# A change to a kernel

A Trainium2 kernel in raw Bass. Each change is traced through the code before it is run; then its result is given, and at the end why.

## The inputs

From the reference program:

~~~python
D_MODEL = 1024
BATCH = 1
SEQ = 256
DEPTH = 1
D_MIX = 2 * D_MODEL
EPS = 1e-6
NEG_INF = -1e30
ATT_WIDTH = D_MIX // 4
ATT_HEAD_DIM = 64
ATT_HEADS = ATT_WIDTH // ATT_HEAD_DIM
MOBA_BLOCK = 256
MOBA_TOPK = 3
MOBA_Q_CHUNK = 32
SSM_WIDTH = D_MIX // 2
SSM_HEAD_DIM = 64
SSM_HEADS = SSM_WIDTH // SSM_HEAD_DIM
SSM_GROUPS = 2
SSM_STATE = 128
SSM_CONV = 4
SSM_CHUNK = 128
SSM_CONV_DIM = SSM_WIDTH + 2 * SSM_GROUPS * SSM_STATE
MLSTM_WIDTH = D_MIX // 4
MLSTM_HEAD_DIM = 128
MLSTM_HEADS = MLSTM_WIDTH // MLSTM_HEAD_DIM
MLSTM_CONV = 4
MLSTM_CHUNK = 128
FFN_HIDDEN = 11 * D_MODEL // 4
FFN_CONV = 3
PROJ_SIZES = (ATT_WIDTH, ATT_WIDTH, ATT_WIDTH,
              SSM_WIDTH, SSM_CONV_DIM, SSM_HEADS,
              2 * MLSTM_WIDTH, MLSTM_WIDTH, MLSTM_WIDTH,
              MLSTM_HEADS, MLSTM_HEADS)
P_IN = sum(PROJ_SIZES)
kernel_name = "hybrid_moba_ssd_mlstm_convglu"
~~~

The reference program's inputs, by name, type and shape:

~~~text
x: float32 [1, 256, 1024]
norm1_w: float32 [1, 1024]
w_in: float32 [1, 1024, 6168]
q_norm_w: float32 [1, 64]
k_norm_w: float32 [1, 64]
ssm_conv_w: float32 [1, 4, 1536]
ssm_conv_b: float32 [1, 1536]
ssm_dt_bias: float32 [1, 16]
ssm_a_log: float32 [1, 16]
ssm_d: float32 [1, 16]
ssm_norm_w: float32 [1, 1024]
mlstm_conv_w: float32 [1, 4, 1024]
mlstm_conv_b: float32 [1, 1024]
mlstm_i_bias: float32 [1, 4]
mlstm_f_bias: float32 [1, 4]
mlstm_norm_w: float32 [1, 512]
w_out: float32 [1, 2048, 1024]
norm2_w: float32 [1, 1024]
ffn_w_up: float32 [1, 1024, 5632]
ffn_conv_w: float32 [1, 3, 2816]
ffn_conv_b: float32 [1, 2816]
ffn_w_down: float32 [1, 2816, 1024]
~~~

## The kernel

This version passes the check below. Parts that the changes do not touch are left out, as marked.

~~~python
from contextlib import ExitStack
import concourse.bass as bass
from concourse import mybir
F32 = mybir.dt.float32
F32R = mybir.dt.float32r
ACT = mybir.ActivationFunctionType
ALU = mybir.AluOpType
AX = mybir.AxisListType
P = 128
EPS = 1e-6
NEG = -1e30
def columns(D, SH):
# ... lines 13 to 25 left out
def build(nc, A, out):
    _, T, D = A["x"].shape
# ... lines 28 to 36 left out
    FC = FH // P
# ... lines 38 to 52 left out
    with ExitStack() as ctx:
# ... lines 54 to 65 left out
        hT_hi, hT_lo = hT[:, :, 0, :], hT[:, :, 1, :]
        mixT_hi = sb("mixT_hi", [P, 8, T], F32R)
        mixT_lo = sb("mixT_lo", [P, 8, T], F32R)
        xn = sb("xn", [P, NT, D])
        yT = xn[:, :, :].rearrange("p a n -> p (a n)").rearrange("p (c t) -> p c t", c=KD)
        stat = sb("stat", [P, 40])
        par = sb("par", [P, P + 4 * FC + 2 + 4 + KD])
        ident = sb("ident", [P, P])
        cmask = sb("cmask", [P, 384])
        ones = sb("ones", [P, P])
        gr = sb("gr", [P, 2, T])
        rbc = sb("rbc", [P, T])
        rdiag = sb("rdiag", [P, NT, P])
        expa = sb("expa", [16, 1])
        ld = sb("ld", [16, T])
        mrow = sb("mrow", [4, T])
        mstart = sb("mstart", [4, 1])
        cols = sb("cols", [P, 6 * 16 + 5 * 4])
        sums = sb("sums", [P, AH, 8])
        sums2 = sb("sums2", [P, 2, NT * AH])
        vaug = sb("vaug", [P, NT, MH, VA])
        mqkT = sb("mqkT", [P, 8, T])
        acc = sb("acc", [P, 2, 2, T])
        junk = acc[:, :, :, :].rearrange("p a b t -> p (a b t)")
        xbcT = sb("xbcT", [P, 12, T])
        qkT = xbcT
        v_att = xbcT[:, 8:12, :].rearrange("p c t -> p (c t)").rearrange("p (c n) -> p c n", c=NT)
        so_b = sb("so_b", [P, 1024])
        so = so_b[:, :].rearrange("p (c n) -> p c n", c=NT)
        rows24 = so_b[0:96, 0:T]
        seg_b = sb("seg_b", [P, 2048])
        seg = seg_b[:, :].rearrange("p (a h c l) -> p a c h l", a=2, c=NT, h=4)
        w24 = seg_b[:, 2 * P:2 * P + KD * 48].rearrange("p (q n) -> p q n", n=16)
        pick = seg_b[0:96, 0:68]
        xdt_b = sb("xdt_b", [P, 2048])
# ... lines 101 to 110 stand in the diff
        ktok = xw_b[:, 0:512].rearrange("p (h e) -> p h e", h=MH)
        Cst = xw_b[:, 512:512 + MH * VA].rearrange("p (h e) -> p h e", h=MH)
        EL = xw_b[:, 0:1024].rearrange("p (c l) -> p c l", c=KD)
        Wm_b = sb("Wm_b", [P, NT * MH * VA])
        Wm = Wm_b[:, 0:1024].rearrange("p (h c t) -> p h c t", h=MH, c=NT)
        w24_b = mixT_hi[:, :, :].rearrange("p c t -> p (c t)")[:, 0:KD * 96]
        w24_both = w24_b.rearrange("p (k n) -> p k n", k=KD)
        w24hi, w24lo = (w24_b.rearrange("p (q h n) -> p q h n", h=2, n=16)[:, :, h, :] for h in range(2))
        nu = Wm_b[:, :].rearrange("p (c h e) -> p c h e", c=NT, h=MH)
        st_b = sb("st_b", [P, 1024])
        Sst = st_b[:, :].rearrange("p (g n) -> p g n", g=NG)
        sw = st_b[:, :].rearrange("p (c h t) -> p c h t", c=NT, h=MH)
        low = st_b[:, :].rearrange("p (h j t) -> p h j t", h=2, j=2)
        gv = mqkT[:, 0:4, :].rearrange("p (h j) t -> p h j t", h=2)
        cb_b = sb("cb_b", [P, 512])
        cbT = cb_b[:, :].rearrange("p (g c l) -> p g c l", g=NG, c=NT)
        glu = cb_b[:, :].rearrange("p (i t) -> p i t", i=2)
        pr = [cb_b[:, 0:384], xw_b[:, 0:384], sz_b[:, 1024:1408], sz_b[:, 1536:1920], seg_b[:, 0:384],
              cb_b[:, 0:384], xw_b[:, 0:384], seg_b[:, 384:768]]
        btok = sb("btok", [P, NG, P])
        gT_hi = mixT_hi[:, 0:4, :].rearrange("p (a i) t -> p a i t", a=2)
        gT_lo = mixT_lo[:, 0:4, :].rearrange("p (a i) t -> p a i t", a=2)
        pj = [ctx.enter_context(nc.psum_tensor(f"pj{i}", [P, 1024], F32)) for i in range(2)]
        mx = [ctx.enter_context(nc.psum_tensor(f"mx{i}", [P, 1024], F32)) for i in range(2)]
        bank = [mx[0][:, 0:512], mx[0][:, 512:1024], mx[1][:, 0:512], mx[1][:, 512:1024]]
        def turned_home(c):
            return bank[c][:, 0:T] if c < 4 else pj[1][:, (c - 4) * T:(c - 3) * T]
        four_low, four = (m[:, :].rearrange("p (b x) -> p b x", b=2)[:, :, 0:2 * VA]
                          .rearrange("p b (h e) -> p b h e", e=VA)[:, :, :, 0:P + 1] for m in mx)
        def home2(c):
            return bank[c % 4][:, c // 4 * T:(c // 4 + 1) * T]
        y_home = (bank[2], bank[1], bank[2], bank[3])
        def four_of(ap):
            return ap.rearrange("p (b h) e -> p b h e", b=2)[:, :, :, 0:P + 1]
        C_DT, C_LD, C_DTE = (0, 16), (32, 48), 80
        C_G, C_ENM, C_WI = (96, 100), (104, 108), 112
# ... lines 147 to 151 left out
        names = """x_in0 x_in1 par_in w24_in consts wdma0 wdma1 wdma2 hi_done lo_done lo_pool unit_done
            w0_in0 w0_in1 w0_in2 w0_first w0_hi w0_lo w1_hi w1_lo ssq0_left ssq0_right ssq1_left ssq1_right root_inv diag0 diag1 rt1 xn_first xn_second hT_ps hi_T lo_T w24_hi w24_lo small_ps rows_copied pick_ready rows_ps
            rows_abs rows_e rows_v rows_l expa_r rows_mx rows_kept mb_spread ldb_even ldb_odd rows_ex rows_sc cols_ps cols_ready
# ... lines 155 to 209 left out
        def ffn_steps(eng, step):
            step(0, 0, first=True)
            with eng.Fori(0, (FJ - 3) // 2) as m:
                step(m * 2 + 1, 1)
                step(m * 2 + 2, 0)
            step(FJ - 2, (FJ - 2) % 2, last=True)
        def lo_ready(eng, u):
# ... lines 217 to 220 left out
            elif isinstance(u, int) and u in POOL_UNITS:
                eng.wait_ge(s.lo_pool, POOL_UNITS.index(u) + 1)
# ... lines 223 to 229 left out
        def _(sp):
# ... lines 231 to 233 left out
            def keep_rows():
                sp.wait_ge(s.rows_mx, 1)
                sp.dma_start(ld_rows.ap().rearrange("o (r t) -> (o r) t", t=T), ld[:, :]).then_inc(s.rows_kept, 16)
                sp.dma_start(m_rows_d.ap().rearrange("o (r t) -> (o r) t", t=T), mrow[:, :]).then_inc(s.rows_kept, 16)
# ... lines 238 to 253 left out
            sp.dma_start(x_sb[:, 1, :], A["x"][0, P:T, :]).then_inc(s.x_in1, 16)
            sp.dma_start(w_b[:, 0:KD + 512], A["w0a"][:, :]).then_inc(s.w0_in0, 16)
            sp.dma_start(w_b[:, KD + 512:KD + 1024], A["w0b"][:, :]).then_inc(s.w0_in1, 16)
            sp.dma_start(w_b[:, KD + 1024:KD + 2048], A["w0c"][:, :]).then_inc(s.w0_in2, 16)
            sp.dma_start(w24, A["w24"].rearrange("p (q n) -> p q n", n=16)).then_inc(s.w24_in, 16)
            for u in range(1, U_OUT):
                slot_free(u)
                sp.dma_start(wraw[:, u % NR, :], in_unit(u)).then_inc(wdma[u % NR], 16)
                if u == 1:
                    sp.dma_start(par[:, :], A["par"][:, :]).then_inc(s.par_in, 16)
                for job, args in rows_jobs.get(u, []):
                    job(*args)
            for i in range(len(OUT_PAIRS)):
                slot_free(U_OUT + i)
                sp.dma_start(wraw[:, (U_OUT + i) % NR, :], out_unit(i)).then_inc(wdma[(U_OUT + i) % NR], 16)
            def load_up(u, slot, j, half):
                slot_free(u)
                sp.dma_start(wraw[:, slot, :], up_unit(j, half)).then_inc(wdma[slot], 16)
            def load_down(u, slot, j):
                slot_free(u)
                sp.dma_start(wraw[:, slot, :], down_unit(j)).then_inc(wdma[slot], 16)
            for half in range(2):
                load_up(U_FFN + half, (U_FFN + half) % NR, 0, half)
            for half in range(2):
                load_up(step_unit(0, half), step_slot(half), 1, half)
            load_down(step_unit(0, 2), step_slot(2), 0)
            with sp.Fori(0, FJ - 2) as m:
                for half in range(2):
                    load_up(step_unit(m + 1, half), step_slot(half), m + 2, half)
                load_down(step_unit(m + 1, 2), step_slot(2), m + 1)
            load_down(step_unit(FJ - 1, 0), step_slot(0), FJ - 1)
            sp.wait_ge(s.res_ready, 2)
            sp.dma_start(out[0, 0:P, :], x_sb[:, 0, :]).then_inc(s.out_done, 16)
            for k in (2, 3, 4):
                t, at, n = TAIL[k]
# ... lines 289 to 295 stand in the diff
            def const(ins):
                n[0] += 1
                ins.then_inc(s.consts, 1)
                pool.wait_ge(s.consts, n[0])
            const(pool.memset(ones[:, :], 1.0))
            const(pool.memset(x_pad[:, :, D:D + 1], (EPS * D) ** 0.5))
            const(pool.memset(ident[:, :], 0.0))
            const(pool.affine_select(out=ident[:, :], in_=ident[:, :], compare_op=ALU.not_equal, fill=1.0, base=0,
                                     pattern=[[-1, P]], channel_multiplier=1))
            const(pool.memset(vaug[:, :, :, P:VA], 1.0))
            const(pool.memset(cmask[:, :], 0.0))
            const(pool.affine_select(out=cmask[:, 0:P], in_=cmask[:, 0:P], compare_op=ALU.is_ge, fill=NEG, base=0,
                                     pattern=[[-1, P]], channel_multiplier=1))
# ... lines 309 to 314 stand in the diff
            pool.wait_ge(s.w24_hi, 1)
            pool.wait_ge(s.w0_lo, 4)
            nc.gpsimd.tensor_tensor(w24lo, w24, w24hi.bitcast(F32), ALU.subtract).then_inc(s.w24_lo, 1)
            def split(u):
                pool.wait_ge(s.hi_done, hi_count(u))
                nc.gpsimd.tensor_tensor(wlo[:, u % NR, :], wraw[:, u % NR, :], whi[:, u % NR, :].bitcast(F32),
# ... lines 321 to 328 stand in the diff
            pool.wait_ge(s.w_exp, MH * NT)
            wv = Wm_b[:, 0:1024].rearrange("p (a t) -> p a t", t=P)
            pool.affine_select(out=wv, in_=wv, compare_op=ALU.is_ge, fill=0.0, base=0,
                               pattern=[[0, MH * NT], [1, P]], channel_multiplier=-1).then_inc(s.w_sel, 1)
            for u in POOL_UNITS:
                if 10 <= u < 13:
                    split(u)
            for j in range(4):
                pool.wait_ge(s.seg_exp, 4 * NT * (j + 1))
                gv = seg_b[:, (j % 2) * 1024:(j % 2 + 1) * 1024].rearrange("p (a l) -> p a l", l=P)
                pool.affine_select(out=gv, in_=gv, compare_op=ALU.is_ge, fill=0.0, base=0,
                                   pattern=[[0, 8], [1, P]], channel_multiplier=-1).then_inc(s.seg_masked, 1)
            for u in POOL_UNITS:
                if u >= 13:
                    split(u)
        @block.scalar
        def _(act):
            def split(u, slot=None, count=None):
                if slot is None:
                    slot, count = u % NR, landed(u)
                act.wait_ge(wdma[slot], count)
                if not isinstance(u, int) or u >= NR:
                    act.wait_ge(s.unit_done, u - NR + 1)
                nc.scalar.copy(whi[:, slot, :], wraw[:, slot, :]).then_inc(s.hi_done, 1)
            def row_norm(ready, ssq, ms, rt, col, between=None):
                for t in range(NT):
                    if t and between:
                        split(between)
                    act.wait_ge(*ready[t])
                    nc.scalar.activation(junk, x_sb[:, t, :], ACT.Square,
                                         accum_out=stat[:, col + t:col + t + 1]).then_inc(ssq, 1)
                    act.wait_ge(ms, t + 1)
                    r = stat[:, col + 2 + t:col + 3 + t]
                    nc.scalar.activation(r, r, ACT.Sqrt).then_inc(rt, 1)
            def transposed_hi(ps_sem, hi_sem, dst, pcol, banks, only=None):
                for b in range(banks) if only is None else [only]:
                    act.wait_ge(ps_sem, b + 1)
                    for i in range(2):
                        c = 2 * b + i
                        nc.scalar.activation(dst[:, c, :], bank[b][:, i * T:(i + 1) * T], ACT.Copy,
                                             scale=par[:, pcol + c:pcol + c + 1]).then_inc(hi_sem, 1)
# ... lines 370 to 372 left out
                c = (g - 3 if g >= 3 else g) * 4 + 2 * b + i
                return (p_mcw + 8 * tap + c, p_mcb + c) if g >= 3 else (p_scw + 12 * tap + c, p_scb + c)
            def conv_low(u):
                act.wait_ge(s.unit_done, u + 1)
                if u >= 4:
                    act.wait_ge(s.conv_sum, u - 3)
                nc.scalar.copy(conv_half(u), part_of(conv_home(u), 1)).then_inc(s.conv_low, 1)
            def conv_base(g, b):
                if g:
                    act.wait_ge(s.conv_sum, 2 * g + b - 1)
                    act.wait_ge(s.conv_act, 2 * g + b - 1)
                else:
                    group_computed(g)
                for i in range(2):
                    w, bias = conv_params(g, b, i, 3)
                    nc.scalar.activation(acc[:, b, i, :], conv_block(g, b, i), ACT.Identity,
                                         bias=par[:, bias:bias + 1], scale=par[:, w:w + 1]).then_inc(s.conv_base, 1)
            def conv_act(g, b):
                act.wait_ge(s.conv_done, 2 * g + b + 1)
                c = (g - 3 if g >= 3 else g) * 4 + 2 * b
                nc.scalar.activation((mqkT if g >= 3 else xbcT)[:, c:c + 2, :], acc[:, b, :, :], ACT.Silu).then_inc(s.conv_act, 1)
            def rows_copy():
                act.wait_ge(s.small_ps, 1)
                nc.scalar.copy(rows24, bank[0][0:96, 0:T]).then_inc(s.rows_copied, 1)
            def rows_table():
                nc.scalar.preload_act_table_set("natural_log_exp_and_others")
            def silu_table():
                nc.scalar.preload_act_table(ACT.Silu)
            def rows_softplus():
                act.wait_ge(s.par_in, 16)
                act.wait_ge(s.rows_abs, 1)
                nc.scalar.activation(r_e, r_e, ACT.Exp, scale=-1.0).then_inc(s.rows_e, 1)
                nc.scalar.activation(expa[:, :], bias3[0:16, 3:4], ACT.Exp).then_inc(s.expa_r, 1)
                act.wait_ge(s.rows_v, 1)
                nc.scalar.activation(r_l, r_v, ACT.Ln).then_inc(s.rows_l, 1)
# ... lines 408 to 418 stand in the diff
                                             bias=cols[:, C_G[c] + h:C_G[c] + h + 1]).then_inc(s.w_exp, 1)
            def bc_copy():
                act.wait_ge(s.bc_ps, 2)
                nc.scalar.copy(cb_b[:, :], bank[0]).then_inc(s.bc_copied, 1)
                nc.scalar.copy(btok[:, :, :].rearrange("p g n -> p (g n)"), bank[1][:, 0:NG * P]).then_inc(s.bc_copied, 1)
            def st_copy():
                act.wait_ge(s.st_ps, 1)
                nc.scalar.copy(st_b[:, :], mx[1][:, :]).then_inc(s.st_copied, 1)
            def el_exp():
                act.wait_ge(s.el_spread, 32)
                nc.scalar.activation(xw_b[:, 0:1024], xw_b[:, 0:1024], ACT.Exp).then_inc(s.el_ready, 1)
            def seg_exp(j):
                act.wait_ge((s.ldb_even, s.ldb_odd)[j % 2], 16 * (j // 2 + 1))
                for c in range(NT):
                    for h in range(4):
                        nc.scalar.activation(seg[:, j % 2, c, h, :], seg[:, j % 2, c, h, :], ACT.Exp,
                                             bias=cols[:, C_LD[c] + 4 * j + h:C_LD[c] + 4 * j + h + 1]).then_inc(s.seg_exp, 1)
            def mv_copy():
                group_computed(G_MV)
                nc.scalar.copy(vaug[:, :, :, 0:P],
                               pj[G_MV % 2][:, :].rearrange("p (c h d) -> p c h d", c=NT, h=MH)).then_inc(s.mv_ready, 1)
            def cst_copy():
                act.wait_ge(s.cst_ps, 1)
                nc.scalar.copy(four_of(Cst), four_low).then_inc(s.cst_copied, 1)
            def nu0_copy():
                act.wait_ge(s.num0_ps, 1)
                nc.scalar.copy(four_of(nu[:, 0, :, :]), four).then_inc(s.nu_part, 1)
            def qk_square(g):
                group_computed(g)
                nc.scalar.activation(qk_rows[:, g - G_AQ, :], pj[g % 2][:, :], ACT.Square).then_inc(s.qk_sq, 1)
            def qk_root(i):
                act.wait_ge(s.qk_ms, i + 1)
                r = sums2[:, i, :]
                nc.scalar.activation(r, r, ACT.Sqrt).then_inc(s.qk_rt, 1)
            def qk_evac(i):
                act.wait_ge(s.qkT_ps, i + 1)
                nc.scalar.activation(qkT[:, 4 * i:4 * i + 4, :], mx[0][:, :].rearrange("p (c t) -> p c t", c=4), ACT.Copy,
                                     scale=par[:, p_qn + i:p_qn + i + 1]).then_inc(s.qk_normed, 1)
            def av_copy():
                group_computed(G_AV)
                nc.scalar.copy(v_att, pj[G_AV % 2][:, :].rearrange("p (c n) -> p c n", c=NT)).then_inc(s.av_ready, 1)
# ... lines 460 to 464 left out
            def exp_table():
                nc.scalar.preload_act_table(ACT.Exp)
            def z_low(i):
                act.wait_ge(s.unit_done, U_Z + i + 1)
                nc.scalar.copy(szT[:, 2 * i:2 * i + 2, :], high(i % 2, 1)).then_inc(s.z_low, 1)
# ... lines 470 to 472 left out
            def p_exp(h):
                act.wait_ge(s.p_masked, h + 1)
                for t, (a, b) in enumerate(((0, P), (P, 384))):
                    nc.scalar.activation(pr[h][:, a:b], pr[h][:, a:b], ACT.Exp, scale=SCALE_A,
                                         bias=sums[:, h, 2 + t:3 + t], accum_out=sums[:, h, 4 + t:5 + t]).then_inc(s.p_exp, 1)
            def pT_copy(h):
# ... lines 479 to 481 left out
                nc.scalar.copy(pT[:, h % 4, :], turned_p(h)).then_inc(s.pT_copied, 1)
            def att_hi(r):
                act.wait_ge(s.o_ps, 2 * r + 2)
                nc.scalar.copy(mixT_hi[:, r, :], out_home(r)).then_inc(s.att_hi, 1)
# ... lines 486 to 494 left out
            def y_hi(g):
                for c in range(4 * g, 4 * g + 4):
                    nc.scalar.activation(hT_hi[:, c, :], yT[:, c, :], ACT.Copy, scale=par[:, p_sn + c:p_sn + c + 1]).then_inc(s.ssmT_hi, 1)
# ... lines 498 to 588 left out
            def piece_hi(u, k):
# ... lines 590 to 593 left out
                cs = slice(k * 512, (k + 1) * 512)
                nc.scalar.copy(whi[:, u, cs], wraw[:, u, cs]).then_inc((s.w0_hi, s.w1_hi)[u], 1)
            def h_hi(c):
                act.wait_ge(s.hT_ps, c + 1 if c < 4 else KD)
                nc.scalar.activation(hT_hi[:, c, :], turned_home(c), ACT.Copy, scale=n1[:, c:c + 1]).then_inc(s.hi_T, 1)
            nc.scalar.preload_act_table(ACT.Sqrt)
            act.wait_ge(s.consts, 2)
            def root_of_mean(t, ready, done, other):
# ... lines 602 to 606 left out
                nc.scalar.activation(stat[:, 2 + t:3 + t], stat[:, 4 + t:5 + t], ACT.Sqrt, bias=stat[:, t:t + 1],
                                     scale=1.0 / D).then_inc(s.rt1, 1)
# ... lines 609 to 611 left out
            nc.scalar.activation(rdiag[:, 1, :], ident[:, :], ACT.Copy, scale=stat[:, 3:4]).then_inc(s.diag1, 1)
            nc.scalar.activation(xn[:, 0, D // 2:D], x_sb[:, 0, D // 2:D], ACT.Copy, scale=stat[:, 2:3]).then_inc(s.xn_first, 1)
# ... lines 614 to 622 left out
            nc.scalar.copy(w24hi, w24).then_inc(s.w24_hi, 1)
# ... lines 624 to 633 left out
            def x2_square(half, t):
                act.wait_ge(s.x2_ready, 2 * half + t + 1)
                cs = slice(half * 512, (half + 1) * 512)
                nc.scalar.activation(xn[:, t, cs], x_sb[:, t, cs], ACT.Square,
                                     accum_out=stat[:, 32 + 2 * half + t:33 + 2 * half + t]).then_inc(s.ssq2, 1)
            def x2_hi(half):
                for c in range(4 * half, 4 * half + 4):
# ... lines 641 to 643 left out
                    nc.scalar.activation(hT_hi[:, c, :], home2(c), ACT.Copy, scale=par[:, p_n2 + c:p_n2 + c + 1]).then_inc(s.h2_hi, 1)
# ... lines 645 to 653 left out
            def low_copy(i, h):
                act.wait_ge(s.unit_done, up_count(i, h))
                nc.scalar.copy(low[:, h, :, :], high(h, 1)).then_inc(s.low_copied, 1)
            def gate_base(i, b):
                act.wait_ge(s.gscaled, i + 1)
                for k in range(2):
                    nc.scalar.activation(acc[:, 0, k, :], gr[:, k, :], ACT.Identity,
                                         bias=par[:, bass.ds(i * 2 + (p_fcb + k), 1)],
                                         scale=par[:, bass.ds(i * 2 + (p_fcw + 2 * FC + k), 1)]).then_inc(s.gbase, 1)
            def last_gate(i, b):
                for k in range(2):
# ... lines 665 to 667 left out
                    nc.scalar.activation(acc[:, 0, k, :], gr[:, k, :], ACT.Identity,
                                         bias=par[:, p_fcb + 2 * i + k:p_fcb + 2 * i + k + 1],
                                         scale=par[:, p_fcw + 2 * FC + 2 * i + k:p_fcw + 2 * FC + 2 * i + k + 1]).then_inc(s.gbase, 1)
# ... lines 671 to 675 left out
                    nc.scalar.copy(gT_hi[:, b, k, :], glu[:, k, :]).then_inc(s.ghi, 1)
# ... lines 677 to 681 left out
            def gate_hi(i, b):
                act.wait_ge(s.gprod, i + 1)
                nc.scalar.copy(gT_hi[:, b, :, :], glu).then_inc(s.ghi, 1)
            def step(i, b, first=False, last=False):
# ... lines 686 to 700 left out
            ffn_steps(act, step)
            last_gate(FJ - 1, (FJ - 1) % 2)
        @block.vector
        def _(dve):
            n = [0]
            def mark(ins):
                n[0] += 1
                ins.then_inc(s.vec, 1)
            def settled():
                dve.wait_ge(s.vec, n[0])
            def link(ins):
                mark(ins)
                settled()
            def heads(ap, k):
                return ap.unsqueeze(2).to_broadcast([P, ap.shape[1], k])
            def split(u, slot=None):
                if isinstance(u, int) and u in POOL_UNITS:
                    return
                if slot is None:
                    slot = u % NR
                dve.wait_ge(s.hi_done, hi_count(u))
                nc.vector.tensor_tensor(wlo[:, slot, :], wraw[:, slot, :], whi[:, slot, :].bitcast(F32),
                                        ALU.subtract).then_inc(s.lo_done, 1)
            def row_norm(ssq, ms, rt, rows, col, before=None):
                for t in range(NT):
                    if before:
                        before(t)
                    r = stat[:, col + 2 + t:col + 3 + t]
                    dve.wait_ge(ssq, t + 1)
                    nc.vector.tensor_scalar(r, stat[:, col + t:col + t + 1], 1.0 / D, EPS, ALU.mult, ALU.add).then_inc(ms, 1)
                    dve.wait_ge(rt, t + 1)
                    link(nc.vector.reciprocal(r, r))
                    nc.vector.tensor_scalar(xn[:, t, :], x_sb[:, t, :], r, None, ALU.mult).then_inc(rows, 1)
            def transposed_lo(hi_sem, lo_sem, dst_hi, dst_lo, pcol, banks, only=None):
                for b in range(banks) if only is None else [only]:
                    dve.wait_ge(hi_sem, 2 * b + 2)
                    for i in range(2):
                        c = 2 * b + i
                        nc.vector.scalar_tensor_tensor(out=dst_lo[:, c, :], in0=bank[b][:, i * T:(i + 1) * T],
# ... lines 740 to 745 stand in the diff
                mark(nc.vector.tensor_scalar(r_u[0:4, 1, :], r_u[0:4, 1, :], bias3[0:4, 1:2], None, ALU.subtract))
                link(nc.vector.tensor_scalar(r_li, bank[1][64:68, 0:T], bias3[64:68, 2:3], None, ALU.add))
                nc.vector.scalar_tensor_tensor(out=r_e, in0=r_u, scalar=-1.0, in1=r_u, op0=ALU.mult, op1=ALU.max).then_inc(s.rows_abs, 1)
                dve.wait_ge(s.rows_e, 1)
                nc.vector.tensor_scalar(r_v, r_e, 1.0, None, ALU.add).then_inc(s.rows_v, 1)
                dve.wait_ge(s.rows_v, 1)
                link(nc.vector.scalar_tensor_tensor(out=r_e, in0=r_v, scalar=1.0, in1=r_e, op0=ALU.subtract, op1=ALU.subtract))
                dve.wait_ge(s.rows_l, 1)
                link(nc.vector.tensor_tensor(r_l, r_l, r_e, ALU.subtract))
                link(nc.vector.scalar_tensor_tensor(out=r_u, in0=r_u, scalar=0.0, in1=r_l, op0=ALU.max, op1=ALU.add))
            def rows_scans():
                dve.wait_ge(s.expa_r, 1)
                link(nc.vector.tensor_scalar(r_dta, r_u[:, 0, :], expa[:, 0:1], -1.0, ALU.mult, ALU.mult))
                for c in range(NT):
                    q = slice(c * P, (c + 1) * P)
                    mark(nc.vector.tensor_tensor_scan(ld[:, q], ones[0:16, :], r_dta[:, q], 0.0, ALU.mult, ALU.add))
                    mark(nc.vector.tensor_tensor_scan(r_cumf[:, q], ones[0:4, :], r_u[0:4, 1, q], 0.0, ALU.mult, ALU.subtract))
                settled()
                link(nc.vector.tensor_tensor(r_g, r_li, r_cumf, ALU.subtract))
                link(nc.vector.tensor_tensor_scan(mrow[:, 0:P], ones[0:4, :], r_g[:, 0:P], 0.0, ALU.mult, ALU.max))
                link(nc.vector.tensor_tensor(mstart[:, :], r_cumf[:, P - 1:P], mrow[:, P - 1:P], ALU.add))
                link(nc.vector.tensor_tensor_scan(mrow[:, P:T], ones[0:4, :], r_g[:, P:T], mstart[:, 0:1], ALU.mult, ALU.max))
# ... lines 768 to 776 stand in the diff
                nc.vector.tensor_tensor(hi, hi, conv_half(u), ALU.add).then_inc(s.conv_sum, 1)
            def conv_taps(g, b):
                dve.wait_ge(s.conv_base, 4 * g + 2 * b + 2)
                for back in (1, 2, 3):
                    for i in range(2):
                        c = (g - 3 if g >= 3 else g) * 4 + 2 * b + i
                        w = (p_mcw + 8 * (3 - back) if g >= 3 else p_scw + 12 * (3 - back)) + c
                        ins = nc.vector.scalar_tensor_tensor(out=acc[:, b, i, back:T], in0=conv_block(g, b, i)[:, 0:T - back],
                                                             scalar=par[:, w:w + 1], in1=acc[:, b, i, back:T],
                                                             op0=ALU.mult, op1=ALU.add)
                        if back == 3 and i == 1:
                            ins.then_inc(s.conv_done, 1)
                        else:
                            mark(ins)
# ... lines 791 to 797 stand in the diff
                def of(ap):
                    return ap.rearrange("p (h d) -> p h d", h=8)
                if c == 0:
                    nc.vector.tensor_tensor(of(xw_b[:, cs]), ps, heads(cols[:, C_DTE + 8 * half:C_DTE + 8 * half + 8], 64), ALU.mult)
                d = C_DT[c] + 8 * half
                nc.vector.tensor_tensor(of(xdt[:, c, cs]), ps, heads(cols[:, d:d + 8], 64), ALU.mult).then_inc(s.xs_done, 1)
            def skip(g):
                dve.wait_ge(s.conv_act, 2 * g + 2)
                for c in range(4 * g, 4 * g + 4):
                    mark(nc.vector.tensor_scalar(yT[:, c, :], xbcT[:, c, :], par[:, p_D + c:p_D + c + 1], None, ALU.mult))
            def inter_evac():
                dve.wait_ge(s.inter_ps, 1)
                dve.wait_ge(s.el_ready, 1)
                for g in range(NG):
                    el = EL[:, 4 * g:4 * g + 4, :]
                    nc.vector.tensor_tensor(el, bank[2 + g].rearrange("p (c l) -> p c l", c=4), el, ALU.mult).then_inc(s.inter_read, 1)
                dve.wait_ge(s.inter_read, NG)
                settled()
                nc.vector.tensor_tensor(yT[:, :, P:T], yT[:, :, P:T], EL, ALU.add).then_inc(s.inter_done, 1)
            def mt(j):
                dve.wait_ge(s.seg_masked, j + 1)
                dve.wait_ge(s.bc_copied, 2)
                for c in range(NT):
                    cb = cbT[:, j // 2, c, :].unsqueeze(1).to_broadcast([P, 4, P])
                    nc.vector.tensor_tensor(seg[:, j % 2, c, :, :], seg[:, j % 2, c, :, :], cb, ALU.mult).then_inc(s.mt_ready, 1)
            def y_add(j):
                dve.wait_ge(s.y_ps, j + 1)
                if j == 0:
                    dve.wait_ge(s.inter_done, 1)
                yv = yT[:, 2 * j:2 * j + 2, :]
                nc.vector.tensor_tensor(yv, yv, y_home[j].rearrange("p (c t) -> p c t", c=2), ALU.add).then_inc(s.y_added, 1)
            def ktok_evac():
                dve.wait_ge(s.kt_ps, 1)
                dve.wait_ge(s.inter_done, 1)
                dve.wait_ge(s.w_sel, 1)
                w = Wm[:, :, 0, P - 1:P].to_broadcast([P, MH, P])
# ... lines 834 to 839 left out
            def int1_evac():
                dve.wait_ge(s.int1_ps, 1)
                wi = cols[:, C_WI:C_WI + 4].rearrange("p (b h) -> p b h", b=2).unsqueeze(3).to_broadcast([P, 2, 2, P + 1])
# ... lines 843 to 848 left out
            def m_rows(c):
# ... lines 850 to 853 left out
                link(nc.vector.tensor_tensor(den, den, cols[:, C_ENM[c]:C_ENM[c] + 4], ALU.max))
# ... lines 855 to 893 left out
            def p_scale(h):
                dve.wait_ge(s.p_exp, 2 * h + 2)
                link(nc.vector.reciprocal(sums[:, h, 6:8], sums[:, h, 4:6]))
                for t, (a, b) in enumerate(((0, P), (P, 384))):
# ... lines 898 to 1026 left out
            def piece_lo(u, k):
                cs = slice(k * 512, (k + 1) * 512)
# ... lines 1029 to 1038 left out
            right = slice(D // 2, D)
# ... lines 1040 to 1046 left out
            dve.wait_ge(s.consts, 4)
# ... lines 1048 to 1071 left out
            def add_mix(half, t):
# ... lines 1073 to 1076 left out
                cs = slice(half * 512, (half + 1) * 512)
# ... lines 1078 to 1135 left out
            def step(i, b, first=False, last=False):
# ... lines 1137 to 1153 left out
            ffn_steps(dve, step)
# ... lines 1155 to 1173 left out
            def add_out(src, k):
                t, at, n = TAIL[k]
                rows = x_sb[:, t, at:at + n]
                return nc.vector.scalar_tensor_tensor(out=rows, in0=src, scalar=stat[:, 38 + t:39 + t], in1=rows, op0=ALU.mult, op1=ALU.add)
# ... lines 1178 to 1186 left out
        def _(pe):
# ... lines 1188 to 1192 left out
            def channels_first(ps, slot, half, turned=None, pieces=None, between=None):
                for k in range(4):
# ... lines 1195 to 1201 left out
                    for c in range(4):
                        w = slice(k * 512 + c * P, k * 512 + (c + 1) * P)
# ... lines 1204 to 1206 left out
            def tokens_first(ps, slot, half):
                for k in range(4):
                    kk = half * 4 + k
                    w = slice(k * 512, (k + 1) * 512)
                    for t in range(NT):
                        q = slice(t * P, (t + 1) * P)
# ... lines 1213 to 1215 left out
            def pairs(home, slot, ks, turned=None):
                for k in ks:
                    if turned:
                        pe.wait_ge(turned, k + 1)
                    for j in range(2):
                        w = slice(k * 256 + j * P, k * 256 + (j + 1) * P)
# ... lines 1222 to 1228 left out
            def rows_times_pair(dst, a_hi, a_lo, slot, first, last, ready=None, z_read=False, ffn=False):
                for k in range(2):
                    if ready:
                        ready(k)
                    for t in range(NT):
                        if z_read and k == 0:
                            pe.wait_ge(s.z_sum, NT + t + 1)
                        q = slice(t * P, (t + 1) * P)
                        for half in range(2):
                            w = slice(k * 1024 + half * 512, k * 1024 + (half + 1) * 512)
# ... lines 1239 to 1241 left out
            def transpose(dst, src, k=P):
                return nc.tensor.transpose(dst, src, ident[0:k, 0:k])
# ... lines 1244 to 1264 left out
                    if t == NT - 1:
                        ins.then_inc(s.hT_ps, 1)
            def first_unit(ps):
                for k in range(4):
                    if k == 1:
                        pe.wait_ge(s.xn_first, 1)
                        turn_right(0)
                        pe.wait_ge(s.xn_second, 1)
                        turn_right(1)
                    pe.wait_ge(s.hi_T, k + 1)
                    if k == 0:
                        pe.wait_ge(s.w0_first, 1)
                    else:
                        pe.wait_ge(s.w0_hi, k)
                    for c in range(4):
                        nc.tensor.matmul(ps[:, c * T:(c + 1) * T], whi[:, 0, k * 512 + c * P:k * 512 + (c + 1) * P], hT_hi[:, k, :],
                                         start=k == 0 and c % 2 == 0, stop=False, skip_group_check=True)
                    pe.wait_ge(s.w0_lo, k + 1)
                    for c in range(4):
                        nc.tensor.matmul(ps[:, c * T:(c + 1) * T], wlo[:, 0, k * 512 + c * P:k * 512 + (c + 1) * P], hT_hi[:, k, :],
                                         start=False, stop=False, skip_group_check=True)
                    pe.wait_ge(s.lo_T, k + 1)
                    for c in range(4):
                        ins = nc.tensor.matmul(ps[:, c * T:(c + 1) * T], whi[:, 0, k * 512 + c * P:k * 512 + (c + 1) * P], hT_lo[:, k, :],
                                               start=False, stop=False, skip_group_check=True)
                return ins
            def small_proj():
                pe.wait_ge(s.w24_lo, 1)
                for k in range(KD):
                    pe.wait_ge(s.lo_T, k + 1)
                    mm(bank[0][0:96, 0:T], w24_both[:, k, :], hT_hi[:, k, :], k == 0, False)
                    ins = mm(bank[0][0:96, 0:T], w24_both[:, k, :], hT_lo[:, k, :], False, k == KD - 1)
                ins.then_inc(s.small_ps, 1)
            def small_sum():
                pe.wait_ge(s.pick_ready, 1)
                pe.wait_ge(s.rows_copied, 1)
# ... lines 1301 to 1320 stand in the diff
                    for i in range(4):
                        ins = transpose(bank[half][:, i * P:(i + 1) * P], xbcT[:, 4 * half + i, c * P:(c + 1) * P])
                    ins.then_inc(s.xs_ps, 1)
            def bc():
                pe.wait_ge(s.conv_act, 6)
                pe.wait_ge(s.xs_done, 4)
                for g in range(NG):
                    for c in range(NT):
                        q = slice(c * P, (c + 1) * P)
                        k = 2 * g + c
                        ins = mm(bank[0][:, k * P:(k + 1) * P], xbcT[:, 8 + g, q], xbcT[:, 10 + g, q])
                ins.then_inc(s.bc_ps, 1)
                for g in range(NG):
                    ins = transpose(bank[1][:, g * P:(g + 1) * P], xbcT[:, 8 + g, 0:P])
                ins.then_inc(s.bc_ps, 1)
            def state():
                pe.wait_ge(s.bc_copied, 2)
                pe.wait_ge(s.conv_done, 8)
                mm(bank[2], btok[:, 0, :], xw_b[:, 0:GC])
                mm(bank[3][:, 0:3 * P], btok[:, 1, :], xw_b[:, GC:GC + 3 * P])
                mm(bank[3][:, 3 * P:GC], btok[:, 1, :], xw_b[:, GC + 3 * P:2 * GC]).then_inc(s.st_ps, 1)
            def inter():
                pe.wait_ge(s.st_copied, 1)
                for g in range(NG):
                    for i in range(4):
                        ins = mm(bank[2 + g][:, i * P:(i + 1) * P], Sst[:, g, i * P:(i + 1) * P], xbcT[:, 10 + g, P:T])
                ins.then_inc(s.inter_ps, 1)
            def y_out(j):
                pe.wait_ge(s.mt_ready, NT * (j + 1))
                if j == 0:
                    pe.wait_ge(s.inter_read, NG)
                elif j == 1:
                    pe.wait_ge(s.bc_copied, 2)
                else:
                    pe.wait_ge(s.nu_part, 2)
                for c in range(NT):
                    for h in range(4):
                        hh = 4 * j + h
                        rows = slice(64 * (h % 2), 64 * (h % 2) + 64)
# ... lines 1360 to 1368 left out
            def scores(c):
# ... lines 1370 to 1374 left out
                q = slice(c * P, (c + 1) * P)
# ... lines 1376 to 1406 left out
            def s_out(h):
# ... lines 1408 to 1414 left out
                hp = slice(64 * (h % 2), 64 * (h % 2) + 64)
# ... lines 1416 to 1490 left out
            pe.wait_ge(s.consts, 1)
            for _ in range(12):
                mm(bank[3][:, 0:P], ones[:, :], ones[:, :])
            pe.wait_ge(s.consts, 4)
# ... lines 1495 to 1535 left out
            for i, kc in enumerate(OUT_PAIRS[:-1]):
# ... lines 1537 to 1548 left out
            def last_pair(half, t):
                kc, u = OUT_PAIRS[-1], U_FFN - 1
                for k in range(2):
                    a_hi, a_lo = mix(kc + k)
                    w = slice(k * 1024 + half * 512, k * 1024 + (half + 1) * 512)
# ... lines 1554 to 1592 left out
            def step(i, b, first=False, last=False):
# ... lines 1594 to 1598 left out
            ffn_steps(pe, step)
            lo_ready(pe, step_unit(FJ - 1, 0))
            b, slot = (FJ - 1) % 2, step_slot(0)
            def tail(k, c):
                t, at, n = TAIL[k]
                q, w = slice(t * P, (t + 1) * P), slice(c * 1024 + at, c * 1024 + at + n)
# ... lines 1605 to 1616 left out
def laid_out(inputs):
    import numpy as np
    x = np.ascontiguousarray(inputs["x"])
    D = x.shape[2]
# ... lines 1621 to 1626 left out
    FC = FH // P
# ... lines 1628 to 1635 left out
    col = 0
    for name in ("norm1_w", "norm2_w", "ssm_conv_w", "ssm_conv_b", "mlstm_conv_w", "mlstm_conv_b", "mlstm_norm_w", "ssm_norm_w",
                 "ffn_conv_w", "ffn_conv_b"):
        v = np.asarray(inputs[name]).reshape(-1, P)
        par[:, col:col + v.shape[0]] = v.transpose(1, 0)
        col += v.shape[0]
    for name in ("q_norm_w", "k_norm_w"):
        v = np.asarray(inputs[name])[0]
        par[0:64, col], par[64:128, col] = v, v
        col += 1
    for i, (name, r) in enumerate((("ssm_dt_bias", 0), ("mlstm_f_bias", 0), ("mlstm_i_bias", 64), ("ssm_a_log", 0))):
        v = np.asarray(inputs[name])[0]
        par[r:r + v.shape[0], col + i] = v
    col += 4
    par[:, col:col + KD] = np.repeat(np.asarray(inputs["ssm_d"])[0], D // SH).reshape(KD, P).transpose(1, 0)
    in_pairs = (1, 2, 3, 4, 10, 11)
    w_rows = np.concatenate([rows for g, o in enumerate(groups)
# ... lines 1653 to 1682 left out
~~~

## The check

Each version is built for the chip and then run in the instruction-level simulator with its race detector on. The run must end, and the outputs must be finite and agree with the reference within bounds. A version can fail by a data race, a semaphore race, a deadlock, NaN or inf, wrong values, a read of memory that it has not written, or a refusal by the build. The simulator fills memory that was never written with NaN and refuses most reads of bytes that still belong to an earlier tile.

## Change 1, to the kernel above

~~~diff
--- before.py
+++ after.py
@@ -101,10 +101,11 @@
         xdt = xdt_b[:, :].rearrange("p (c n) -> p c n", c=NT)
         pT = xdt_b[:, 0:4 * 384].rearrange("p (a n) -> p a n", a=4)
         r_u, r_e, r_v, r_l = (xdt_b[0:16, i * 512:(i + 1) * 512].rearrange("r (a t) -> r a t", a=2) for i in range(4))
+        turned_b = xdt_b[:, 0:384]
         sz_b = sb("sz_b", [P, 2048])
         szT = sz_b[:, :].rearrange("p (c t) -> p c t", c=KD)
         qk_rows = sz_b[:, :].rearrange("p (i n) -> p i n", i=2)
-        r_li, r_cumf, r_g, r_enm, r_wi = (sz_b[0:4, i * T:(i + 1) * T] for i in range(5))
+        r_li, r_cumf, r_g, r_enm = (sz_b[0:4, i * T:(i + 1) * T] for i in range(4))
         r_dec = sz_b[0:16, 5 * T:6 * T]
         r_dta = sz_b[0:16, 6 * T:7 * T]
         xw_b = sb("xw_b", [P, 1056])
@@ -289,7 +290,7 @@
                 sp.wait_ge(s.res_ready, k + 1)
                 sp.dma_start(out[0, P:T, at:at + n], x_sb[:, t, at:at + n]).then_inc(s.out_done, 16)
             sp.wait_ge(s.out_done, 16 * 4)
-        NCONST = 9
+        NCONST = 10
         @block.gpsimd
         def _(pool):
             n = [0]
@@ -309,6 +310,7 @@
             const(pool.affine_select(out=cmask[:, P:384], in_=cmask[:, P:384], compare_op=ALU.is_ge, fill=NEG, base=P,
                                      pattern=[[-1, T]], channel_multiplier=1))
             const(pool.memset(mrow[:, :], 0.0))
+            const(pool.memset(turned_b, 0.0))
             assert n[0] == NCONST
             pool.wait_ge(s.w0_in0, 16)
             pool.tensor_copy(whi[:, 0, 0:512], wraw[:, 0, 0:512]).then_inc(s.w0_first, 1)
@@ -321,8 +323,10 @@
                                         ALU.subtract).then_inc(s.lo_pool, 1)
             pool.wait_ge(s.lo_done, 3)
             split(5)
-            pool.wait_ge(s.rows_ex, 3)
-            nc.gpsimd.tensor_tensor(r_dec[:, 0:P], r_dec[:, 0:P], r_u[:, 0, 0:P], ALU.mult).then_inc(s.rows_sc, 1)
+            pool.wait_ge(s.lo_pool, 1)
+            pool.wait_ge(s.rows_ex, 1)
+            nc.gpsimd.tensor_tensor(turned_b[64:80, 0:P], r_dec[:, 0:P], r_u[:, 0, 0:P], ALU.mult).then_inc(s.rows_sc, 1)
+            pool.wait_ge(s.rows_sc, 1)
             for u in POOL_UNITS:
                 if 5 < u < 10:
                     split(u)
@@ -408,11 +412,15 @@
             def rows_exps():
                 act.wait_ge(s.rows_mx, 1)
                 nc.scalar.activation(r_dec[:, 0:P], ld[:, 0:P], ACT.Exp, bias=ld[:, P - 1:P], scale=-1.0).then_inc(s.rows_ex, 1)
-                nc.scalar.activation(r_enm, r_enm, ACT.Exp, scale=-1.0).then_inc(s.rows_ex, 1)
-                nc.scalar.activation(r_wi[:, P:T], mrow[:, P:T], ACT.Exp, bias=mstart[:, 0:1], scale=-1.0).then_inc(s.rows_ex, 1)
+                for c, row in enumerate((32, 64)):
+                    nc.scalar.activation(turned_b[row:row + 4, 2 * P:3 * P], r_enm[:, c * P:(c + 1) * P], ACT.Exp,
+                                         scale=-1.0).then_inc(s.rows_ex, 1)
+                nc.scalar.activation(turned_b[64:68, P:T], mrow[:, P:T], ACT.Exp, bias=mstart[:, 0:1], scale=-1.0).then_inc(s.rows_ex, 1)
+                nc.scalar.copy(turned_b[32:48, 0:T], ld[:, :]).then_inc(s.rows_ex, 1)
+                nc.scalar.copy(turned_b[96:100, 0:T], r_g).then_inc(s.rows_ex, 1)
             def w_exp():
                 act.wait_ge(s.mb_spread, 16)
-                act.wait_ge(s.cols_ready, 3)
+                act.wait_ge(s.cols_ready, 6)
                 for h in range(MH):
                     for c in range(NT):
                         nc.scalar.activation(Wm[:, h, c, :], Wm[:, h, c, :], ACT.Exp, scale=-1.0,
@@ -740,6 +748,7 @@
                                                        scalar=par[:, pcol + c:pcol + c + 1], in1=dst_hi[:, c, :].bitcast(F32),
                                                        op0=ALU.mult, op1=ALU.subtract).then_inc(lo_sem, 1)
             def rows_softplus():
+                dve.wait_ge(s.consts, 10)
                 dve.wait_ge(s.rows_ps, 1)
                 mark(nc.vector.tensor_scalar(r_u[:, 0, :], bank[1][0:16, 0:T], bias3[0:16, 0:1], None, ALU.add))
                 link(nc.vector.tensor_scalar(r_u[:, 1, :], bank[1][32:48, 0:T], -1.0, None, ALU.mult))
@@ -768,9 +777,16 @@
                 nc.vector.tensor_tensor(r_enm, r_cumf, mrow[:, :], ALU.add).then_inc(s.rows_mx, 1)
             def cols_copy():
                 dve.wait_ge(s.cols_ps, 1)
-                nc.vector.tensor_scalar(cols[:, C_LD[0]:C_LD[1] + 16], bank[0][:, C_LD[0]:C_LD[1] + 16], -1.0, None, ALU.mult).then_inc(s.cols_ready, 1)
-                nc.vector.tensor_copy(cols[:, 0:C_LD[0]], bank[0][:, 0:C_LD[0]]).then_inc(s.cols_ready, 1)
-                nc.vector.tensor_copy(cols[:, C_DTE:116], bank[0][:, C_DTE:116]).then_inc(s.cols_ready, 1)
+                def two(at, n, step=P):
+                    return bank[0][:, at:at + 2 * step].rearrange("p (c x) -> p c x", c=2)[:, :, 0:n]
+                def both(at, n):
+                    return cols[:, at:at + 2 * n].rearrange("p (c x) -> p c x", c=2)
+                nc.vector.tensor_scalar(both(C_LD[0], 16), two(32, 16), -1.0, None, ALU.mult).then_inc(s.cols_ready, 1)
+                nc.vector.tensor_copy(both(C_DT[0], 16), two(0, 16)).then_inc(s.cols_ready, 1)
+                nc.vector.tensor_copy(cols[:, C_DTE:C_DTE + 16], bank[0][:, 64:80]).then_inc(s.cols_ready, 1)
+                nc.vector.tensor_copy(both(C_G[0], 4), two(96, 4)).then_inc(s.cols_ready, 1)
+                nc.vector.tensor_copy(both(C_ENM[0], 4), two(2 * P + 32, 4, 32)).then_inc(s.cols_ready, 1)
+                nc.vector.tensor_copy(cols[:, C_WI:C_WI + 4], bank[0][:, P + 64:P + 68]).then_inc(s.cols_ready, 1)
             def conv_sum(u):
                 dve.wait_ge(s.conv_low, u - 1)
                 hi = part_of(conv_home(u), 0)
@@ -791,7 +807,7 @@
                     if back < 3:
                         settled()
             def xs_evac(c, half):
-                dve.wait_ge(s.cols_ready, 3)
+                dve.wait_ge(s.cols_ready, 6)
                 dve.wait_ge(s.xs_ps, 2 * c + half + 1)
                 ps = bank[half].rearrange("p (h d) -> p h d", h=8)
                 cs = slice(half * GC, (half + 1) * GC)
@@ -1301,20 +1317,15 @@
                 mm(bank[1][0:68, 0:T], pick, rows24).then_inc(s.rows_ps, 1)
             def cols_turn():
                 pe.wait_ge(s.rows_sc, 1)
-                pe.wait_ge(s.rows_ex, 3)
+                pe.wait_ge(s.rows_ex, 6)
                 pe.wait_ge(s.conv_done, 5)
-                lo, hi = slice(0, P), slice(P, T)
-                for col, src in ((C_DT[0], r_u[:, 0, lo]), (C_DT[1], r_u[:, 0, hi]), (C_LD[0], ld[:, lo]), (C_LD[1], ld[:, hi]),
-                                 (C_DTE, r_dec[:, lo])):
-                    transpose(bank[0][:, col:col + 16], src, 16)
-                for col, src in ((C_G[0], r_g[:, lo]), (C_G[1], r_g[:, hi]), (C_ENM[0], r_enm[:, lo]), (C_ENM[1], r_enm[:, hi]),
-                                 (C_WI, r_wi[:, hi])):
-                    ins = transpose(bank[0][:, col:col + 4], src, 4)
+                for i in range(3):
+                    ins = transpose(bank[0][:, i * P:(i + 1) * P], turned_b[:, i * P:(i + 1) * P])
                 ins.then_inc(s.cols_ps, 1)
             def xs_turn(c):
                 if c == 0:
                     pe.wait_ge(s.conv_act, 4)
-                    pe.wait_ge(s.cols_ready, 3)
+                    pe.wait_ge(s.cols_ready, 6)
                 else:
                     pe.wait_ge(s.xs_done, 2)
                 for half in range(2):
~~~

### Trace

1. Hunks in order.
 - `turned_b = xdt_b[:, 0:384]` is a new view. `r_wi` is dropped, and `r_enm` stays at `sz_b` columns 3T:4T.
 - `NCONST` goes from 9 to 10, with a Pool memset of `turned_b`.
 - Pool: waits on `lo_pool` 1 and `rows_ex` 1, a product written to `turned_b[64:80, 0:P]`, and a wait on `rows_sc`.
 - ACT `rows_exps`: six increments of `rows_ex`, five of the six outputs in `turned_b`. `w_exp` waits for `cols_ready` 6.
 - DVE: `rows_softplus` waits for `consts` 10. `cols_copy` becomes six instructions. `xs_evac` waits for 6.
 - PE: `cols_turn` becomes three 128x128 transposes into `bank[0]` columns 0:384. `xs_turn` waits for 6.

2. Layout of `turned_b`. `r_u` is `xdt_b[0:16, 0:512]` split by T=256, so `r_u[:, 0, :]` is rows 0:16, columns 0:256 of `turned_b`. `r_u[:, 1, 0:128]` is rows 0:16, columns 256:384. The new writes are:
 - rows 32:48, columns 0:256: `ld`
 - rows 64:80, columns 0:128: the product
 - rows 64:68, columns 128:256: wi
 - rows 96:100, columns 0:256: `r_g`
 - rows 32:36 and rows 64:68, columns 256:384: enm of chunks 0 and 1
 None of these rectangles overlap. `r_e` starts at column 512 and stays outside.

3. Does the memset destroy `r_u`? The memset covers rows 0:16 too. The first printed write to `r_u` is in `rows_softplus`, now behind `dve.wait_ge(s.consts, 10)`. The tenth `const` is the memset itself, issued before `pool.wait_ge(s.w0_in0, 16)`, so the new wait depends on no later work. Waits for 1, 2 and 4 are met by the same leading constants as before, since the new one is appended last. Any earlier use of `xdt_b` in left-out lines cannot be seen; the printed aliases (`xdt`, `pT`, the `r_` rows) have none.

4. Are ACT's writes ordered after the memset? ACT starts with `act.wait_ge(s.rows_mx, 1)`. That increment sits on a DVE instruction after the wait for `consts` 10, so the chain is memset, DVE, ACT. `r_g`, `mrow` and `mstart` were completed through `link` before the final add. `r_enm` is that final add, which carries `rows_mx`, and `ld` was closed by `settled()`. ACT reads only finished data.

5. Count of `rows_ex`: decay gives 1, the enm loop (32, 64) gives 2 and 3, wi gives 4, the `ld` copy 5, the `r_g` copy 6. PE waits for 6. Pool waits for 1, which is the decay instruction, the only one it needs. All increments come from ACT, whose queue is strict FIFO, so 1 cannot be met by a later one.

6. Pool product. It reads `r_dec[:, 0:P]` (ACT, `rows_ex` 1) and `r_u[:, 0, 0:P]` (DVE, through `rows_mx` before `rows_ex`). Inputs start at partition 0 and the output at 64. Is such a shift legal on this engine? The Trainium skill, in its GPSIMD page, says core k works on its own 16 partitions, but it states no ban on an output at another start partition and no permission either. 64 is a quadrant start and all operands have shape [16, 128] in SBUF. This remains a small risk of refusal. The same page warns that consecutive Pool instructions are no barrier between cores. The memset of rows 64:80 was waited for in `const`; `split(5)` is covered by `pool.wait_ge(s.lo_pool, 1)`, assuming 5 is the first Pool unit, and its bytes are unrelated anyway; the following splits are behind `pool.wait_ge(s.rows_sc, 1)`. That wait is met by the product's own increment, so no cycle arises. Weakening `rows_ex` from 3 to 1 only lets Pool start sooner.

7. ACT operands. Inputs start at 0; outputs start at 32, 64, 64, 32 and 96, all quadrant starts, with 4 or 16 rows. `mstart[:, 0:1]` has partitions 0:4 like `mrow`. Shapes: enm [4,128] to [4,128]; `turned_b[64:68, P:T]` [4,128]; `ld` [16,256]; `r_g` [4,256]. `r_wi` has no remaining use in the diff's consumers: the old exp and the old transpose both went.

8. PE reads all 128 rows of three blocks. Could a NaN sit in them? Rows outside step 2's rectangles are zero from the memset. Rows 0:16 of block 2 are `r_u[:, 1, 0:128]`; it is written over all 16 rows from `bank[1][32:48]`, inside the 68 rows that `pick` produces, and softplus leaves it finite. Its transposed columns 256:272 are never copied. PE's ordering: `rows_sc` covers the Pool product and memset, `rows_ex` 6 covers ACT and transitively DVE. Every byte is written and ordered.

9. PSUM. The blocks end at column 384, under the 512 of one bank. Formerly columns 0:64 and 80:116 were written; are 64:80 and 116:384 busy? The wait `conv_done` 5 is retained. `conv_taps` increments `conv_done` after both i=0 and i=1 are finished in a half. Exact conv homes are left out. A home that shares this bank would already have met the old writes to columns 0:64 and 80:116, but its other columns cannot be checked from the printed text. `rows_copy` read `bank[0][0:96, 0:T]` well before, since the rows chain depends on it. DVE reads only after `cols_ps`, attached to the last transpose; matmuls complete in order. Next, `xs_turn` rewrites bank 0 after `cols_ready` 6, the last copy.

10. Indices in `cols_copy`.
 - `two(32, 16)`: columns 32:288 split by 128 gives 32:48 and 160:176, into `cols` 32:64; chunk 1's `ld` rows are at 128+32=160. Correct, with -1 kept.
 - `two(0, 16)` gives 0:16 and 128:144 into 0:32.
 - DTE: bank 64:80 into 80:96, from rows 64:80 of block 0.
 - `two(96, 4)` gives 96:100 and 224:228 into 96:104.
 - `two(288, 4, 32)` gives 288:292 and 320:324 into 104:112; block 2 rows 32 and 64 land at 256+32 and 256+64.
 - WI: bank 192:196 into 112:116, from block 1 row 64.
 All destinations match `C_DT`, `C_LD`, `C_DTE`, `C_G`, `C_ENM`, `C_WI`. Shapes are [P,2,16], [P,2,4], [P,16] or [P,4] on both sides, fp32, with a single PSUM input each.

11. Consumers of `cols`: `w_exp`, `xs_evac` and `xs_turn` all moved to 6, the number of increments. `xs_evac` writes `xdt` over `turned_b` after `xs_ps`, which follows the three transposes on PE, so that reuse is closed. Readers in left-out lines cannot be checked; on DVE they follow the wait for 6 if issued after `xs_evac`.

12. Weighing: layout, counts and ordering agree. The riskiest new access is the full 128-row read of `turned_b`, closed by `const(pool.memset(turned_b, 0.0))` together with `pe.wait_ge(s.rows_sc, 1)` and `pe.wait_ge(s.rows_ex, 6)`. Residual doubt lies in Pool's partition shift and in unseen uses of `xdt_b` or bank 0. The forecast is that this version passes.

Verdict before the run: it passes the check (chance of passing: 86 in 100).

### Result

The version passed the check.

## Why change 1 passed

A near version failed with a data race:

~~~text
RaceCondition: Serialization hazard (Pool instruction with Q7 core 4 writing SBUF partitions 64-79 then Pool instruction with Q7 core 0 writing SBUF partitions 64-79): the earlier instruction is Pool instruction #18 and engine Pool is only synchronized with Pool instructions through #17 when the current instruction issues; two Q7 cores both reading, or both writing, the same 16 SBUF partitions at the same time can corrupt data and hang the Pool engine (seen on trn2 hardware). Make the Pool engine wait for the earlier instruction's completion before it issues the current one.
Earlier instruction:
[cut]
~~~

From that version to this one:

~~~diff
--- before.py
+++ after.py
@@ -324,6 +324,8 @@
             pool.wait_ge(s.lo_done, 3)
             split(5)
+            pool.wait_ge(s.lo_pool, 1)
             pool.wait_ge(s.rows_ex, 1)
             nc.gpsimd.tensor_tensor(turned_b[64:80, 0:P], r_dec[:, 0:P], r_u[:, 0, 0:P], ALU.mult).then_inc(s.rows_sc, 1)
+            pool.wait_ge(s.rows_sc, 1)
             for u in POOL_UNITS:
                 if 5 < u < 10:
~~~

The easiest place to break is the Pool product into `turned_b[64:80, 0:P]`. Its output starts at partition 64, and the message counts the Q7 cores from there: core 0 writes partitions 64-79. A full-height Pool instruction such as the subtract of `split(5)` starts at 0, so its core 4 writes those same partitions. The cores are not held in step by queue order, as the skill's GPSIMD page states; the rule against two cores on one group of 16 partitions comes from the message.

The near version lacked `pool.wait_ge(s.lo_pool, 1)`. Its message names core 4, then core 0, both writing 64-79, with the earlier instruction unsynchronised; the later one is the product, the only printed Pool instruction whose output starts at 64, and the earlier one is the subtract of `split(5)`, printed directly before it. Of the two added lines only this wait stands before the product, so only it can order that pair. The added wait consumes the increment that `split` puts on its subtract. The second added line, `pool.wait_ge(s.rows_sc, 1)`, guards the mirror case, product then a later full-height split; no run shows that pair separately.

Elsewhere the memset fills the unused rows, DVE waits for `consts` 10, PE waits for `rows_sc` 1 and six `rows_ex` increments, and `w_exp` and `xs_evac`, which read `cols`, and `xs_turn`, which rewrites the bank, wait for the six `cols_ready` increments. `seg_exp` and `int1_evac` also read `cols` and have no such wait in their printed lines; they rely on earlier waits of their own engines.

On a chip. No chip run of this version is shown, and a pass in the simulator leaves that open.

The trace in hindsight. The forecast was right. Step 6 decided it, quoting both waits, but its reason was partly false. "its bytes are unrelated anyway" treats different bytes as enough; the hazard goes by partitions, and both instructions write 64-79 from different cores, 4 and 0. Its "core k works on its own 16 partitions" holds for start 0 only; with output start 64, core 0 has 64-79. Step 12 ranked the 128-row read as riskiest; the near failure was on the Pool pair. Step 11's list of consumers is wrong too: `xs_turn` does not read `cols`, and the printed readers `seg_exp`, `int1_evac` and `m_rows` are missing from it.

The result settles for the checker the doubts on the partition shift, unseen uses of `xdt_b` and the upper columns of `bank[0]`. Steps 3, 9 and 11 rested in part on left-out lines, and step 6 assumed unit 5 is the first Pool unit.

To carry over. When a Pool instruction gets an operand that starts at a partition other than 0, work out which Q7 core takes each 16 partitions there and in the Pool instructions before and after it, also those not next to it. Where the cores differ, look for a wait on the earlier one's completion, even if the bytes are different.
